# A change to a kernel

A Trainium2 kernel in raw Bass. Each change is traced through the code before it is run; then its result is given, and at the end why.

## The inputs

From the reference program:

~~~python
D_MODEL = 1024
BATCH = 1
SEQ = 1024
DEPTH = 1
ATTN_HEADS = 16
ATTN_KV_HEADS = 4
ATTN_HEAD_DIM = 64
ATTN_GROUPS = ATTN_HEADS // ATTN_KV_HEADS
ATTN_WIDTH = ATTN_HEADS * ATTN_HEAD_DIM
ATTN_KV_WIDTH = ATTN_KV_HEADS * ATTN_HEAD_DIM
WINDOW = 128
ATTN_BLOCK = 128
MLSTM_HEADS = 8
MLSTM_QK_DIM = 64
MLSTM_V_DIM = 128
MLSTM_QK_WIDTH = MLSTM_HEADS * MLSTM_QK_DIM
MLSTM_V_WIDTH = MLSTM_HEADS * MLSTM_V_DIM
MLSTM_CHUNK = 64
CONV_WIDTH = 4
FORGET_BIAS_LO = 3.0
FORGET_BIAS_HI = 6.0
M_INIT = -1e30
RMS_EPS = 1e-6
SPLIT_SIZES = (ATTN_WIDTH, ATTN_KV_WIDTH, ATTN_KV_WIDTH, ATTN_WIDTH,
               MLSTM_QK_WIDTH, MLSTM_QK_WIDTH, MLSTM_V_WIDTH, MLSTM_HEADS, MLSTM_HEADS,
               MLSTM_V_WIDTH, MLSTM_V_WIDTH, D_MODEL, D_MODEL)
SPLIT_IDX = tuple(sum(SPLIT_SIZES[:i + 1]) for i in range(len(SPLIT_SIZES) - 1))
PROJ_WIDTH = sum(SPLIT_SIZES)
F_GATE_OFFSET = sum(SPLIT_SIZES[:8])
kernel_name = 'hybrid_swa_sink_mlstm_gated_merge'
def setup_inputs(seed: int = 0) -> dict:
    key = jax.random.key(seed)
    ks = jax.random.split(key, 12)
    nrm = jax.random.normal
    x = nrm(ks[0], (BATCH, SEQ, D_MODEL), jnp.float32)
    norm_w = 1.0 + 0.02 * nrm(ks[1], (DEPTH, D_MODEL), jnp.float32)
    w_in = nrm(ks[2], (DEPTH, D_MODEL, PROJ_WIDTH), jnp.float32) * (D_MODEL ** -0.5)
    b_in = 0.01 * nrm(ks[3], (DEPTH, PROJ_WIDTH), jnp.float32)
    b_in = b_in.at[:, F_GATE_OFFSET:F_GATE_OFFSET + MLSTM_HEADS].add(
        jnp.linspace(FORGET_BIAS_LO, FORGET_BIAS_HI, MLSTM_HEADS, dtype=jnp.float32))
    attn_sinks = 0.5 * nrm(ks[4], (DEPTH, ATTN_HEADS), jnp.float32)
    conv_w = nrm(ks[5], (DEPTH, CONV_WIDTH, 2 * MLSTM_QK_WIDTH), jnp.float32) * (CONV_WIDTH ** -0.5)
    conv_b = 0.01 * nrm(ks[6], (DEPTH, 2 * MLSTM_QK_WIDTH), jnp.float32)
    mlstm_norm_w = 1.0 + 0.02 * nrm(ks[7], (DEPTH, MLSTM_V_WIDTH), jnp.float32)
    w_branch_attn = nrm(ks[8], (DEPTH, ATTN_WIDTH, D_MODEL), jnp.float32) * (ATTN_WIDTH ** -0.5)
    w_branch_mlstm = nrm(ks[9], (DEPTH, MLSTM_V_WIDTH, D_MODEL), jnp.float32) * (MLSTM_V_WIDTH ** -0.5)
    w_out = nrm(ks[10], (DEPTH, D_MODEL, D_MODEL), jnp.float32) * (D_MODEL ** -0.5)
    final_norm_w = 1.0 + 0.02 * nrm(ks[11], (D_MODEL,), jnp.float32)
    return {'x': x, 'norm_w': norm_w, 'w_in': w_in, 'b_in': b_in, 'attn_sinks': attn_sinks,
            'conv_w': conv_w, 'conv_b': conv_b, 'mlstm_norm_w': mlstm_norm_w,
            'w_branch_attn': w_branch_attn, 'w_branch_mlstm': w_branch_mlstm,
            'w_out': w_out, 'final_norm_w': final_norm_w}
def setup_inputs(seed=0):
    import zlib
    import numpy as np
    out = dict(_drawn_inputs(seed))
    spreads = {}
    factors = {'norm_w': 6.757,
     'attn_sinks': 200.0,
     'conv_b': 64.0,
     'mlstm_norm_w': 110.849,
     'final_norm_w': 22.621}
    for name, (base, spread) in spreads.items():
        noise = np.random.default_rng([zlib.crc32(name.encode()), seed]).standard_normal(out[name].shape)
        drawn = base * np.exp(spread * noise) if base else spread * noise
        out[name] = __import__('jax').numpy.asarray(drawn.astype(out[name].dtype))
    for name, factor in factors.items():
        out[name] = (out[name] * factor).astype(out[name].dtype)
    return out
~~~

## The kernel

This version passes the check below. Parts that the changes do not touch are left out, as marked.

~~~python
import concourse.bass as bass
from concourse import mybir
from contextlib import ExitStack
F32 = mybir.dt.float32
F32R = mybir.dt.float32r
BF16 = mybir.dt.bfloat16
I8 = mybir.dt.int8
ALU = mybir.AluOpType
ACT = mybir.ActivationFunctionType
AXX = mybir.AxisListType.X
ds = bass.ds
P = 128
D = 1024
T = 1024
KT = D // P
NB = T // P
HEADS, KV, HD = 16, 4, 64
GR = HEADS // KV
MH, MK, MV = 8, 64, 128
# ... lines 20 to 22 left out
BANK = 512
Q0, K0, V0, Z0 = 0, 1024, 1280, 1536
MQ0, MK0, MV0, MI0, MF0, MO0, MZ0, GA0, GM0 = 2560, 3072, 3584, 4608, 4616, 4624, 5648, 6672, 7696
R_Q, R_K, R_V, R_Z, R_MQ, R_MK, R_MV, R_O, R_MZ, R_GA, R_GM = 0, 8, 10, 12, 20, 24, 28, 36, 44, 52, 60
R_NORM, R_MNORM, R_CONVW, R_CONVB, ROWS = 68, 76, 84, 116, 124
S1, S2, S3, S4, S5 = 0, 5, 21, 37, 77
S6 = 85
TERMS = 3
MMS = 2 * KT * TERMS
# ... lines 32 to 37 left out
def later(i):
    return not (isinstance(i, int) and i == 0)
# ... lines 40 to 43 left out
def build(nc, x, norm_w, w_in, b_in, sinks, conv_w, conv_b, mnorm_w, wba, wbm, w_out, fnorm_w, out):
    ctx = ExitStack()
    with ctx:
        def sb(name, shape, dt=F32, stack=None):
            return (stack or ctx).enter_context(nc.sbuf_tensor(name, shape, dt))
        def sem(name):
            return ctx.enter_context(nc.semaphore(name))
# ... lines 51 to 55 left out
        ev = [sb(f"ev{s}", [P, T]) for s in range(2)]
        ident = sb("ident", [P, P])
        ident_b = sb("ident_b", [P, P], BF16)
        par = sb("par", [P, ROWS])
# ... lines 60 to 78 left out
        neg_max = sb("neg_max", [P, GR])
        sink_in = sb("sink_in", [P, GR])
        sink_exp = sb("sink_exp", [P, GR])
        row_sum = sb("row_sum", [P, GR])
        row_inv = sb("row_inv", [P, GR])
        tok_gate = sb("tok_gate", [P, NB, 4, 2])
# ... lines 85 to 87 left out
        den_inv = sb("den_inv", [P, NB, 2])
        def aliased(groups):
            made = []
            for g in groups:
# ... lines 92 to 119 stand in the diff
        parity_sel = pT_cur[0:MH, 1, :]
        (raw_q, raw_k, mq_pad, mk_T, v1, h_tok, gates, z_buf, tanh_buf, dmat, s_T, inter, k_w, state,
         c_heads, junk) = ml
        g_i, g_f, g_t1, g_t2, g_t3, g_t4, g_t5 = gt[:7]
        c_hi = gt[7]
        ps = ctx.enter_context(nc.psum_tensor("ps", [P, 8, BANK], F32))
        X = [4, 5, 6, 7]
        def dense_ps(t):
            return ps[:, 2 * slot(t):2 * slot(t) + 2, :].rearrange("p b n -> p (b n)")
        scr_a = nc.dram_tensor("branch_a_scratch", [KT, P, T], F32).ap()
        scr_g = nc.dram_tensor("tanh_gm_scratch", [KT, P, T], F32).ap()
# ... lines 131 to 136 left out
        tile_out = sem("tile_out")
# ... lines 138 to 147 left out
        g_log = sem("g_log")
        g_rows = sem("g_rows")
        g_exp = sem("g_exp")
        g_turned = sem("g_turned")
# ... lines 152 to 157 stand in the diff
        max_ready = sem("max_ready")
        exp_ready = sem("exp_ready")
        probs_ready = sem("probs_ready")
        probs_turned = sem("probs_turned")
        pT_ready = sem("pT_ready")
        pv_done = sem("pv_done")
        attn_ready = sem("attn_ready")
        z_tanh = sem("z_tanh")
        u_ready = sem("u_ready")
# ... lines 167 to 186 left out
        m_root = sem("m_root")
        m_h = sem("m_h")
        m_h_turned = sem("m_h_turned")
        mz_tanh = sem("mz_tanh")
# ... lines 191 to 200 stand in the diff
        mt_ready = sem("mt_ready")
        fn_in = sem("fn_in")
        x_again = [sem(f"x_again{s}") for s in range(2)]
        res_ready = sem("res_ready")
# ... lines 205 to 207 left out
        y_ready = sem("y_ready")
        y_out = [sem(f"y_out{s}") for s in range(2)]
        passed = sem("passed")
# ... lines 211 to 224 stand in the diff
            for row, src in ((R_Q, b_in[0:MI0]), (R_O, b_in[MO0:GM0 + D]), (R_NORM, norm_w),
                             (R_MNORM, mnorm_w), (R_CONVB, conv_b)):
                rows = src.shape[0] // P
                sp.dma_start(param_rows[row:row + rows, :], src.rearrange("(r n) -> r n", n=P)).then_inc(params_in, 16)
# ... lines 229 to 233 left out
            for i in range(4):
                sp.dma_start(xs[:, 2 * i:2 * i + 2, :], x_rows[:, 2 * i:2 * i + 2, :]).then_inc(x_in[i], 16)
# ... lines 236 to 238 left out
            def weights(t0, tiles):
                cols = [c if isinstance(c, int) else sp.snap(c) for _, _, c in tiles]
                need = [n if isinstance(n, int) else sp.snap(n) for n in (t0 + j - 1 for j, _, _ in tiles)]
                for (j, src, _), c, n in zip(tiles, cols, need):
                    until(sp, w_split, n)
                    sp.sem_inc(sp_passed, 1)
                    s = slot(S2 + j)
                    sp.dma_start(w_raw[:, s], src[:, :, ds(c, P)]).then_inc(w_in_sem[s], 16)
# ... lines 247 to 260 left out
                (8, w_cols, GM0 + 2 * P * p), (9, w_cols, GM0 + P + 2 * P * p)]))
            def branch_m_step(i):
                weights(S5 + 2 * i, [(0, wbm_cols, 2 * P * i), (1, wbm_cols, P + 2 * P * i)])
# ... lines 264 to 285 stand in the diff
                done = [value(2 * i + j + 1) for j in range(2)]
                rows = [value(2 * i + j) for j in range(2)]
                ahead = [value(2 * i + j + 2) for j in range(2)]
# ... lines 289 to 295 stand in the diff
                    sp.dma_start(out_rows[:, ds(rows[j], 1), :].rearrange("p a n -> p (a n)"), ev[j][:])\
                        .then_inc(y_out[j], 16)
            out_step(0)
# ... lines 299 to 306 left out
        def _(pool):
# ... lines 308 to 368 left out
        def _(pe):
            def dense(t, s, lo, hi, rhs_hi=hT_hi, rhs_lo=hT_lo, gate=None):
                for m in range(lo, hi):
# ... lines 372 to 380 left out
                    mm = nc.tensor.matmul(ps[:, 2 * s + b, :], w[:, k, :], r_[:, k, b * BANK:(b + 1) * BANK],
# ... lines 382 to 387 left out
            nc.tensor.transpose(ps[:, X[3], 0:ROWS], param_rows[0:ROWS, :], ident[0:ROWS, 0:ROWS]).then_inc(params_T, 1)
            for half in range(2):
                for k in range(KT):
# ... lines 391 to 396 left out
                    for j in range(4):
                        t = 4 * half + j
                        mm = nc.tensor.transpose(ps[:, k, j * P:(j + 1) * P], xs[:, t, k * P:(k + 1) * P], ident[:])
                    mm.then_inc(x_turned, 1)
# ... lines 401 to 404 left out
            for c in range(NB):
                mm = nc.tensor.transpose(ps[:, X[c // 4], (c % 4) * P:(c % 4 + 1) * P],
                                         g_t4[:, c * P:(c + 1) * P], ident[:])
            nc.tensor.matmul(ps[:, X[2], 0:PAIRS * NB], parity_sel,
# ... lines 409 to 411 left out
            pe.wait_ge(tile_out, S2 - 1)
            for n, (buf, t) in enumerate(((ev[1], 3), (ev[0], 4))):
                until(pe, tile_out, t + 1)
                for c in range(NB):
                    mm = nc.tensor.transpose(ps[:, X[2 * n + c // 4], (c % 4) * P:(c % 4 + 1) * P],
                                             buf[:, c * P:(c + 1) * P], ident[:])
# ... lines 418 to 444 stand in the diff
                            pe.wait_ge(tile_out, t0 + 2)
                        else:
# ... lines 447 to 461 stand in the diff
                            o = ps[64 * r:64 * r + 64, X[3], 0:2 * P]
                            mm = nc.tensor.matmul(o, v_head[:, m, :], pT_cur[:, r:GR:2, :], start=True, stop=(m == 0))
# ... lines 464 to 469 stand in the diff
                dense(S3 + 1 + 2 * i, 0, 0, MMS, u_hi, u_lo, gate=u_split)
            looped(pe, KT, branch_a_step)
            def mlstm_step(p):
                t0 = S4 + 10 * p
                for j in range(4):
                    dense(t0 + j, slot(S4 + j), 0, MMS)
                done = [0]
                def more(hi):
                    lo = done[0]
                    for j in range(6):
                        a, b = max(lo, j * MMS), min(hi, (j + 1) * MMS)
                        if a < b:
                            dense(t0 + 4 + j, slot(S4 + j), a - j * MMS, b - j * MMS)
                    done[0] = hi
                def turn_v(j):
                    pe.wait_ge(tile_out, t0 + 3 + j)
                    for c in range(NB):
                        mm = nc.tensor.transpose(ps[:, X[2 * j + c // 4], (c % 4) * P:(c % 4 + 1) * P],
                                                 ev[j][:, c * P:(c + 1) * P], ident[:])
                    mm.then_inc(m_v_turned, 1)
                if later(p):
                    pe.wait_ge(u_ready, KV + p)
# ... lines 492 to 499 left out
                for c in range(NB):
# ... lines 501 to 509 left out
                    mm = nc.tensor.transpose(ps[:, X[1], 2 * P:3 * P], mk_T[:, tok], ident[:])
# ... lines 511 to 556 left out
        def _(act):
            A = nc.scalar.activation
# ... lines 559 to 561 left out
            for half in range(2):
                for j in range(4):
# ... lines 564 to 567 left out
                    ins = A(ev[0][:], xs[:, t, :], ACT.Square, accum_out=sumsq[:, t:t + 1])
# ... lines 569 to 571 left out
            for half in range(2):
                for k in range(KT):
                    act.wait_ge(x_turned, KT * half + k + 1)
                    A(hT_hi[:, k, half * BANK:(half + 1) * BANK], ps[:, k, :], ACT.Copy,
                      scale=par[:, R_NORM + k:R_NORM + k + 1]).then_inc(hT_hi_ready, 1)
            act.wait_ge(tile_done, 1)
            A(g_i[0:8, :], dense_ps(0)[0:8, :], ACT.Identity, bias=gate_bias[0:8, :])
            A(g_f[0:8, :], dense_ps(0)[32:40, :], ACT.Identity, bias=gate_bias[32:40, :]).then_inc(tile_out, 1)
# ... lines 580 to 584 left out
            A(g_t1[0:8, :], g_t1[0:8, :], ACT.Ln, bias=1.0).then_inc(g_log, 1)
            for t in (1, 2):
                act.wait_ge(tile_done, t + 1)
                for half in range(2):
                    g = 2 * (t - 1) + half
                    for r in range(2):
                        ins = A(k_dup[64 * r:64 * r + 64, g, :], dense_ps(t)[64 * half:64 * half + 64, :], ACT.Identity,
                                bias=par[64 * half:64 * half + 64, R_K + t - 1:R_K + t])
                ins.then_inc(tile_out, 1)
                if t == 1:
# ... lines 595 to 598 left out
                    A(decay[:], g_f[0:8, :].rearrange("h (c n) -> h c n", n=P)[:, :, P - 1], ACT.Exp)
                    act.drain()
                    for q in range(PAIRS):
                        ins = A(decay_rows[:, q, :], decay[:], ACT.Copy, scale=pair_mask[:, q, 0:1])
# ... lines 603 to 609 stand in the diff
                A(ev[t % 2][:], dense_ps(t), ACT.Identity, bias=par[:, R_V + t - 3:R_V + t - 2]).then_inc(tile_out, 1)
            def attention_step(g):
# ... lines 612 to 618 stand in the diff
                        act.wait_ge(u_ready, g)
                    else:
                        act.wait_ge(v_turned, 2)
# ... lines 622 to 645 stand in the diff
                z_tile(1)
            looped(act, KV, attention_step)
            act.wait_ge(u_ready, KV)
            act.wait_ge(pv_done, KV * NB)
            for k in range(KT):
                A(u_hi[:, k, :], U[:, k, :], ACT.Copy).then_inc(u_hi_ready, 1)
            def branch_a_step(i):
# ... lines 653 to 655 left out
                A(ev[0][:], dense_ps(S3), ACT.Tanh, scale=0.5, bias=par_half[:, ds(R_GA + i, 1)]).then_inc(tile_out, 1)
                act.wait_ge(tile_done, t0 + 2)
                until(act, branch_a_out, 16 * i)
                A(ev[1][:], dense_ps(S3 + 1), ACT.Copy).then_inc(tile_out, 1)
                act.wait_ge(branch_a, i + 1)
                act.dma_start(scr_a[ds(i, 1)].rearrange("a p n -> p (a n)"), ev[1][:]).then_inc(branch_a_out, 16)
            looped(act, KT, branch_a_step)
            def mlstm_step(p):
                t0 = S4 + 10 * p
                for j, (raw, row) in enumerate(((raw_q, R_MQ), (raw_k, R_MK))):
                    act.wait_ge(tile_done, t0 + 1 + j)
                    A(raw[:, 3:], dense_ps(S4 + j), ACT.Identity, bias=par[:, ds(row + p, 1)]).then_inc(tile_out, 1)
# ... lines 668 to 671 left out
                def v_tile(j):
# ... lines 673 to 677 left out
                    A(ev[j][:], dense_ps(S4 + j), ACT.Identity, bias=par[:, ds(R_MV + j + 2 * p, 1)]).then_inc(tile_out, 1)
# ... lines 679 to 714 left out
                for c in range(NB):
# ... lines 716 to 718 left out
                    for j in range(2):
                        ins = A(dmat[:, j, :], ps[:, X[0], j * P:(j + 1) * P], ACT.Exp, bias=tok_gate[:, c, 0, j:j + 1])
                    ins.then_inc(m_decay, 1)
                    if c:
                        act.wait_ge(m_state, 8 * p + c)
                        for j in range(2):
                            ins = A(inter[:, j, :], ps[:, X[3], j * (MV + 1):(j + 1) * (MV + 1)], ACT.Copy,
                                    scale=tok_gate[:, c, 1, j:j + 1])
                        ins.then_inc(m_inter, 1)
# ... lines 728 to 743 left out
            for k in range(KT):
                act.wait_ge(u_ready, KV + (k // 2) + 1)
                A(hT_hi[:, k, :], U[:, k, :], ACT.Copy).then_inc(u_hi_ready, 1)
            def branch_m_step(i):
                for j in range(2):
                    act.wait_ge(tile_done, S5 + 1 + j + 2 * i)
                    if not later(i):
                        act.wait_ge(gm_out[j], 16 * PAIRS)
                    else:
# ... lines 753 to 760 stand in the diff
            act.wait_ge(merged_ready, KT)
            act.wait_ge(tile_done, S6)
            def token_tile(n, j):
                A(mt_hi[j], merged[:, :, ds(P * n, P)], ACT.Copy).then_inc(mt_hi_ready, 1)
# ... lines 765 to 767 left out
            def out_step(i):
                for j in range(2):
                    act.wait_ge(tile_done, S6 + 1 + 2 * i + j)
                    if later(i):
                        act.wait_ge(y_out[j], 16 * i)
                    A(ev[j][:], dense_ps(S6 + j), ACT.Copy, scale=0.5).then_inc(tile_out, 1)
                    if not (isinstance(i, int) and i == NB // 2 - 1):
                        token_tile(2 * (i + 1) + j, j)
                    act.wait_ge(res_ready, 2 * i + j + 1)
                    A(squares, ev[j][:], ACT.Square, accum_out=sumsq[:, j:j + 1]).then_inc(res_sumsq, 1)
# ... lines 778 to 784 left out
        def _(dve):
            V = nc.vector
            for half in range(2):
                cols = rstd[:, 4 * half:4 * half + 4]
                dve.wait_ge(x_sumsq, half + 1)
                V.tensor_scalar(cols, sumsq[:, 4 * half:4 * half + 4], 1.0 / D, EPS, ALU.mult, ALU.add).then_inc(x_var, 1)
# ... lines 791 to 793 left out
                for j in range(4):
                    t = 4 * half + j
                    ins = V.tensor_scalar(xs[:, t, :], xs[:, t, :], rstd[:, t:t + 1], None, ALU.mult)
                ins.then_inc(x_norm, 1)
            for half in range(2):
                for k in range(KT):
                    part = slice(half * BANK, (half + 1) * BANK)
# ... lines 801 to 823 left out
            V.tensor_tensor(chunks(logf), chunks(g_t4[0:8, :]),
                            chunks(b_)[:, :, P - 1:P].to_broadcast([MH, NB, P]), ALU.add).then_inc(g_rows, 1)
            V.tensor_copy(c_hi[0:8, :], b_)
            dve.drain()
            V.tensor_tensor(c_split[32:40, :], b_, c_hi[0:8, :].bitcast(F32), ALU.subtract)
            V.tensor_copy(c_split[0:8, :], c_hi[0:8, :].bitcast(F32))
            for n in range(2):
                dve.wait_ge(v_turned, n + 1)
                for b in range(2):
                    ins = V.tensor_copy(v_tok[:, 4 * b:4 * b + 4, n * P:(n + 1) * P],
                                        ps[:, X[2 * n + b], :].rearrange("p (c n) -> p c n", n=P))
                ins.then_inc(v_ready, 1)
# ... lines 836 to 852 stand in the diff
                    dve.drain()
                    V.tensor_reduce(row_max[:], pr[:], AXX, ALU.max)
                    dve.drain()
                    sink = sink_tab[:, ds(GR * g, GR)]
                    V.scalar_tensor_tensor(row_max[:], row_max[:], HD ** -0.5, sink, ALU.mult, ALU.max)
                    dve.drain()
                    V.tensor_tensor(sink_in[:], sink, row_max[:], ALU.subtract)
                    V.tensor_scalar(neg_max[:], row_max[:], -1.0, None, ALU.mult).then_inc(max_ready, 1)
                def normalise(n):
                    pr = probs[n % 2]
                    dve.wait_ge(exp_ready, NB * g + n + 1)
                    V.tensor_tensor(row_inv[:], row_sum[:], sink_exp[:], ALU.add)
# ... lines 865 to 869 left out
                    V.tensor_tensor(pr[:], pr[:], row_inv[:].unsqueeze(2).to_broadcast([P, GR, P]), ALU.mult)\
                        .then_inc(probs_ready, 1)
                def select(n):
                    dve.wait_ge(probs_turned, NB * g + n + 1)
                    if n:
                        dve.wait_ge(pv_done, NB * g + n)
                    src = ps[:, X[2], :].rearrange("p (h n) -> p h n", n=P)
                    ins = V.tensor_tensor(pT_cur[:], src, cur_T[:].unsqueeze(1).to_broadcast([P, GR, P]), ALU.mult)
                    if n:
# ... lines 879 to 888 stand in the diff
                    V.scalar_tensor_tensor(silu_z[:, j, :], ev[j][:], 1.0, silu_z[:, j, :], ALU.add, ALU.mult)
# ... lines 890 to 900 stand in the diff
                dve.wait_ge(u_hi_ready, k + 1)
                V.tensor_tensor(u_lo[:, k, :], U[:, k, :], u_hi[:, k, :].bitcast(F32), ALU.subtract).then_inc(u_split, 1)
            def branch_a_step(i):
                dve.wait_ge(tile_out, S3 + 2 + 2 * i)
                V.scalar_tensor_tensor(ev[1][:], ev[0][:], 1.0, ev[1][:], ALU.add, ALU.mult).then_inc(branch_a, 1)
# ... lines 906 to 910 left out
            for r in range(2):
                V.memset(mq_pad[64 * (1 - r):64 * (1 - r) + 64, r, :], 0.0)
            def mlstm_step(p):
# ... lines 914 to 921 stand in the diff
                    V.tensor_scalar(c_heads[:, j, :], c_split[:], head_col[:, ds(2 * p + j, 1)], None, ALU.mult)
                dve.drain()
                V.tensor_scalar(tok_gate[:, :, 1, :], tok_gate[:, :, 1, :], 0.5 * MK ** -0.5, None, ALU.mult)
                V.tensor_scalar(pair_norm[:], pair_norm[:], 0.25, None, ALU.mult).then_inc(m_tabs, 1)
                for j, (raw, dst) in enumerate(((raw_q, z_buf), (raw_k, mk_T))):
                    dve.wait_ge(tile_out, t0 + 1 + j)
                    tap = lambda n: par[:, ds(R_CONVW + 8 * n + 4 * j + p, 1)]
                    V.tensor_scalar(dst[:], raw[:, 3:T + 3], tap(3), par[:, ds(R_CONVB + 4 * j + p, 1)], ALU.mult, ALU.add)
                    for n in range(3):
                        dve.drain()
                        ins = V.scalar_tensor_tensor(dst[:], raw[:, n:T + n], tap(n), dst[:], ALU.mult, ALU.add)
                    ins.then_inc(m_conv, 1)
                    dve.wait_ge(m_tanh, 2 * p + j + 1)
                    if j == 0:
                        for r in range(2):
                            rows = slice(64 * r, 64 * r + 64)
                            ins = V.scalar_tensor_tensor(mq_pad[rows, r, :], tanh_buf[rows, :], 1.0, z_buf[rows, :],
                                                         ALU.add, ALU.mult)
                    else:
                        ins = V.scalar_tensor_tensor(mk_T[:], tanh_buf[:], 1.0, mk_T[:], ALU.add, ALU.mult)
                    ins.then_inc(m_qk, 1)
                for j in range(2):
                    dve.wait_ge(m_v_turned, 2 * p + j + 1)
                    for b in range(2):
                        ins = V.tensor_copy(v1[:, 4 * b:4 * b + 4, j, 0:MV],
                                            ps[:, X[2 * j + b], :].rearrange("p (c n) -> p c n", n=P))
                    ins.then_inc(m_v_ready, 1)
# ... lines 949 to 954 left out
                for c in range(NB):
# ... lines 956 to 959 left out
                    for j in range(2):
                        ins = V.tensor_scalar(k_w[:, j, :], ps[:, X[1], 2 * P + MK * j:2 * P + MK * (j + 1)],
# ... lines 962 to 970 left out
                    else:
# ... lines 972 to 974 left out
                        V.tensor_tensor(h_c, num, inter[:].rearrange("p j n -> p (j n)"), ALU.add).then_inc(m_state, 1)
# ... lines 976 to 986 left out
                V.tensor_scalar(rstd[:], sumsq[:], 1.0 / MV, EPS, ALU.mult, ALU.add).then_inc(m_var, 1)
# ... lines 988 to 993 left out
                V.tensor_tensor(hv, hv, rstd[:].unsqueeze(2).to_broadcast([P, 2 * NB, MV]), ALU.mult).then_inc(m_h, 1)
                dve.wait_ge(m_h_turned, p + 1)
                for j in range(2):
                    for b in range(2):
                        part = slice(b * BANK, (b + 1) * BANK)
                        ins = V.scalar_tensor_tensor(U[:, ds(j + 2 * p, 1), part].rearrange("p a n -> p (a n)"),
                                                     ps[:, X[2 * j + b], :], pair_norm[:, j:j + 1], gates[:, j, part],
                                                     ALU.mult, ALU.mult)
                ins.then_inc(u_ready, 1)
            looped(dve, PAIRS, mlstm_step)
            dve.drain()
# ... lines 1005 to 1016 stand in the diff
                    row = ds(2 * i + j, 1)
                    dve.wait_ge(wo_hi_ready, 2 * i + j + 1)
                    V.tensor_tensor(wo_lo[:, row, :], wo_raw[:, row, :], wo_hi[:, row, :].bitcast(F32), ALU.subtract)\
                        .then_inc(wo_split, 1)
            looped(dve, KT // 2, branch_m_step)
            def token_tile(n, j):
                dve.wait_ge(mt_hi_ready, n + 1)
                V.tensor_tensor(mt_lo[j], merged[:, :, ds(P * n, P)], mt_hi[j].bitcast(F32), ALU.subtract).then_inc(mt_ready, 1)
            token_tile(0, 0)
            token_tile(1, 1)
            dve.wait_ge(fn_in, 16)
            def out_step(i):
# ... lines 1029 to 1035 stand in the diff
                    dve.wait_ge(res_sumsq, 2 * i + j + 1)
                    V.tensor_scalar(r, sumsq[:, j:j + 1], 1.0 / D, EPS, ALU.mult, ALU.add).then_inc(res_var, 1)
                    dve.wait_ge(res_root, 2 * i + j + 1)
                    V.reciprocal(r, r)
                    dve.drain()
                    V.scalar_tensor_tensor(ev[j][:], ev[j][:], r, fnw, ALU.mult, ALU.mult).then_inc(y_ready, 1)
# ... lines 1042 to 1045 left out
def kernel(x, norm_w, w_in, b_in, attn_sinks, conv_w, conv_b, mlstm_norm_w, w_branch_attn, w_branch_mlstm,
           w_out, final_norm_w):
# ... lines 1048 to 1050 left out
    ins = {"x": x[0], "norm_w": norm_w[0], "w_in": w_in[0], "b_in": b_in[0], "attn_sinks": attn_sinks[0],
# ... lines 1052 to 1064 left out
~~~

## The check

Each version is built for the chip and then run in the instruction-level simulator with its race detector on. The run must end, and the outputs must be finite and agree with the reference within bounds. A version can fail by a data race, a semaphore race, a deadlock, NaN or inf, wrong values, a read of memory that it has not written, or a refusal by the build. The simulator fills memory that was never written with NaN and refuses most reads of bytes that still belong to an earlier tile.

## Change 1, to the kernel above

~~~diff
--- before.py
+++ after.py
@@ -92,28 +92,28 @@
                 with ExitStack() as st:
                     made.append([sb(*a, stack=st) for a in g])
             return made
-        (gate_T, c_split), (th_gm,) = aliased([
-            [("gate_T", [P, NB, P]), ("c_split", [40, T])],
-            [("th_gm", [P, 2, T])]])
-        ctx.enter_context(nc.sbuf_tensor("hold_gates", [P, 2, T], F32))
+        (gate_T, c_split), (th0,) = aliased([
+            [("gate_T", [P, NB, 4, MH]), ("c_split", [40, T])],
+            [("th0", [P, T])]])
+        ctx.enter_context(nc.sbuf_tensor("hold_gates", [P, 5, 2 * P], F32))
         (xs,), gt, (U,), (wo_hi,) = aliased([
             [("xs", [P, NB, T])],
             [(f"gt{i}", [P, T]) for i in range(7)] + [("gt_r", [P, T], F32R)],
             [("U", [P, KT, T])],
             [("wo_hi", [P, KT, T], F32R)]])
         ctx.enter_context(nc.sbuf_tensor("hold_u", [P, KT, T], F32))
-        att, (u_hi, u_lo), ml, (merged, wo_lo), (_, wo_raw) = aliased([
-            [("k_dup", [P, KV, T]), ("v_tok", [P, NB, KV * HD]), ("k_pad", [P, 2, T]), ("v_head", [P, NB, HD]),
-             ("q_T", [P, 2, T]), ("attn_T", [P, 2, T]), ("silu_z", [P, 2, T]),
+        att, (u_hi, u_lo), ml, (merged, wo_lo, th1), (_, wo_raw) = aliased([
+            [("k_dup", [P, KV, T]), ("v_tok", [P, NB, KV * HD]), ("k_hi", [P, T], F32R), ("k_lo", [P, T], F32R), ("v_head", [P, NB, HD]),
+             ("q_split", [P, GR, T], F32R), ("silu_z", [P, 2, T]),
              ("probs0", [P, GR, P]), ("probs1", [P, GR, P]), ("pT_cur", [P, GR, P]), ("pT_prev", [P, GR, P])],
             [("u_hi", [P, KT, T], F32R), ("u_lo", [P, KT, T], F32R)],
             [("raw_q", [P, T + 3]), ("raw_k", [P, T + 3]), ("mq_pad", [P, 2, T]), ("mk_T", [P, T]),
              ("v1", [P, NB, 2, MV + 1]), ("h_tok", [P, NB, 2, MV + 1]), ("gates", [P, 2, T]), ("z_buf", [P, T]),
              ("tanh_buf", [P, T]), ("dmat", [P, 2, P]), ("s_T", [P, 2, P]), ("inter", [P, 2, MV + 1]),
              ("k_w", [P, 2, MK]), ("state", [P, MV + 1]), ("c_heads", [40, 2, T], F32R), ("junk", [P, MV])],
-            [("merged", [P, KT, T]), ("wo_lo", [P, KT, T], F32R)],
+            [("merged", [P, KT, T]), ("wo_lo", [P, KT, T], F32R), ("th1", [P, T])],
             [("under_merged", [P, KT, T]), ("wo_raw", [P, KT, T])]])
-        k_dup, v_tok, k_pad, v_head, q_T, attn_T, silu_z, probs0, probs1, pT_cur, pT_prev = att
+        k_dup, v_tok, k_hi, k_lo, v_head, q_split, silu_z, probs0, probs1, pT_cur, pT_prev = att
         probs = [probs0, probs1]
         param_rows = pT_prev[:, 0, :]
         ones8 = pT_cur[0:MH, 0, :]
@@ -152,6 +152,8 @@
         g_ready = sem("g_ready")
         v_turned = sem("v_turned")
         v_ready = sem("v_ready")
+        q_hi_ready = sem("q_hi_ready")
+        q_split_ready = sem("q_split_ready")
         kv_head_ready = sem("kv_head_ready")
         scores_done = sem("scores_done")
         cur_copied = sem("cur_copied")
@@ -191,10 +193,10 @@
         mz_used = sem("mz_used")
         gm_ready = sem("gm_ready")
         gm_out = [sem(f"gm_out{s}") for s in range(2)]
-        wo_in = sem("wo_in")
+        wo_in = [sem(f"wo_in{s}") for s in range(2)]
         wo_hi_ready = sem("wo_hi_ready")
         wo_split = sem("wo_split")
-        merged_in = sem("merged_in")
+        merged_in = [sem(f"merged_in{s}") for s in range(2)]
         th_in = [sem(f"th_in{s}") for s in range(2)]
         merged_ready = sem("merged_ready")
         mt_hi_ready = sem("mt_hi_ready")
@@ -211,14 +213,16 @@
         sp_passed = sem("sp_passed")
         mt_hi = [hT_hi[:, s, :].rearrange("p (k n) -> p k n", k=KT) for s in range(2)]
         mt_lo = [hT_lo[:, s, :].rearrange("p (k n) -> p k n", k=KT) for s in range(2)]
-        x_tile = th_gm
+        th_gm = [th0, th1]
         fnw = w_raw[:, 0].rearrange("p k n -> p (k n)")
         squares = w_raw[:, 1].rearrange("p k n -> p (k n)")
+        both_blocks = ps[:, X[0]:X[1] + 1, :].rearrange("p b (h w n) -> p (b h) w n", h=2, w=2)
         block = ctx.enter_context(nc.Block())
         w_cols = w_in.rearrange("(k p) n -> p k n", p=P)
         wba_cols = wba.rearrange("(k p) n -> p k n", p=P)
         wbm_cols = wbm.rearrange("(k p) n -> p k n", p=P)
         x_rows = x.rearrange("(t p) d -> p t d", p=P)
+        wo_rows = w_out.rearrange("(k p) n -> p k n", p=P)
         out_rows = out.rearrange("(t p) d -> p t d", p=P)
         @block.sync
         def _(sp):
@@ -264,22 +268,23 @@
                 if not later(i):
                     sp.wait_ge(u_split, KT + 1)
                     sp.wait_ge(branch_a_out, 16 * KT)
-                    sp.dma_start(merged[:], scr_a.rearrange("k p n -> p k n")).then_inc(merged_in, 16)
-                    sp.dma_start(wo_raw[:], w_out.rearrange("(k p) n -> p k n", p=P)).then_inc(wo_in, 16)
                 rows = [2 * i + j if isinstance(i, int) else sp.snap(2 * i + j) for j in range(2)]
                 used = [2 * i + j - 1 if isinstance(i, int) else sp.snap(2 * i + j - 1) for j in range(2)]
                 for j in range(2):
                     if later(i):
-                        sp.wait_ge(merged_ready, used[j])
+                        sp.wait_ge(wo_split, used[j])
                     else:
                         sp.wait_ge(gm_out[j], 16 * PAIRS)
-                    sp.dma_start(th_gm[:, j, :], scr_g[ds(rows[j], 1)].rearrange("a p n -> p (a n)")).then_inc(th_in[j], 16)
+                    sp.dma_start(th_gm[j][:], scr_g[ds(rows[j], 1)].rearrange("a p n -> p (a n)")).then_inc(th_in[j], 16)
+                    row = ds(rows[j], 1)
+                    sp.dma_start(merged[:, row, :], scr_a[row].rearrange("a p n -> p a n")).then_inc(merged_in[j], 16)
+                    sp.dma_start(wo_raw[:, row, :], wo_rows[:, row, :]).then_inc(wo_in[j], 16)
             looped(sp, KT // 2, branch_m_step)
             sp.wait_ge(w_split, S6)
             sp.dma_start(fnw, fnorm_w.partition_broadcast(P)).then_inc(fn_in, 16)
             sp.wait_ge(merged_ready, KT)
             for j in range(2):
-                sp.dma_start(x_tile[:, j, :], x_rows[:, j, :]).then_inc(x_again[j], 16)
+                sp.dma_start(th_gm[j][:], x_rows[:, j, :]).then_inc(x_again[j], 16)
             def out_step(i):
                 last = isinstance(i, int) and i == NB // 2 - 1
                 value = lambda v: v if isinstance(v, int) else sp.snap(v)
@@ -289,7 +294,7 @@
                 if not last:
                     for j in range(2):
                         sp.wait_ge(res_ready, done[j])
-                        sp.dma_start(x_tile[:, j, :], x_rows[:, ds(ahead[j], 1), :].rearrange("p a n -> p (a n)"))\
+                        sp.dma_start(th_gm[j][:], x_rows[:, ds(ahead[j], 1), :].rearrange("p a n -> p (a n)"))\
                             .then_inc(x_again[j], 16)
                 for j in range(2):
                     sp.wait_ge(y_ready, done[j])
@@ -418,27 +423,27 @@
                 mm.then_inc(v_turned, 1)
             pe.wait_ge(v_ready, 2)
             def scores(n):
-                for b, at in ((0, n), (1, n - 1)):
-                    if at < 0:
-                        continue
-                    for j in range(2):
-                        mm = nc.tensor.matmul(ps[:, X[b], 2 * j * P:2 * (j + 1) * P], q_T[:, j, n * P:(n + 1) * P],
-                                              k_pad[:, :, at * P:(at + 1) * P], start=True, stop=True)
+                first = max(n - 1, 0)
+                for h in range(GR):
+                    o = ps[:, X[h // 2], (h % 2) * 2 * P + (P if n == 0 else 0):(h % 2 + 1) * 2 * P]
+                    for part in (k_hi, k_lo):
+                        mm = nc.tensor.matmul(o, q_split[:, h, n * P:(n + 1) * P], part[:, first * P:(n + 1) * P],
+                                              start=(part is k_hi), stop=(part is k_lo))
                 return mm
             def attention_step(g):
                 t0 = S2 + 4 * g
                 dense(t0, 1, 0, MMS)
                 dense(t0 + 1, 0, 0, MMS)
                 done = [0]
-                def z_tiles(n):
-                    hi = 2 * MMS * (n + 1) // (NB + 1)
+                def z_tiles(hi):
                     lo = done[0]
                     for j in range(2):
                         a, b = max(lo, j * MMS), min(hi, (j + 1) * MMS)
                         if a < b:
                             dense(t0 + 2 + j, 1 - j, a - j * MMS, b - j * MMS)
                     done[0] = hi
-                for n in range(NB + 1):
+                z_tiles(lead)
+                for n in range(NB + 2):
                     if n < NB:
                         if n == 0:
                             pe.wait_ge(kv_head_ready, g + 1)
@@ -447,15 +452,9 @@
                             pe.wait_ge(cur_copied, NB * g + n)
                             pe.wait_ge(max_ready, NB * g + n)
                         scores(n).then_inc(scores_done, 1)
-                    if n >= 1:
-                        pe.wait_ge(probs_ready, NB * g + n)
-                        for h in range(GR):
-                            mm = nc.tensor.transpose(ps[:, X[2], h * P:(h + 1) * P], probs[(n - 1) % 2][:, h, :], ident[:])
-                        mm.then_inc(probs_turned, 1)
-                    z_tiles(n)
-                    if n >= 1:
-                        m = n - 1
-                        pe.wait_ge(pT_ready, NB * g + n)
+                    if n >= 2:
+                        m = n - 2
+                        pe.wait_ge(pT_ready, NB * g + m + 1)
                         if m >= 1:
                             pe.wait_ge(attn_ready, NB * g + m)
                         for r in range(2):
@@ -464,6 +463,14 @@
                             if m:
                                 mm = nc.tensor.matmul(o, v_head[:, m - 1, :], pT_prev[:, r:GR:2, :], start=False, stop=True)
                         mm.then_inc(pv_done, 1)
+                    if 1 <= n <= NB:
+                        pe.wait_ge(probs_ready, NB * g + n)
+                        for h in range(GR):
+                            mm = nc.tensor.transpose(ps[:, X[2], h * P:(h + 1) * P], probs[(n - 1) % 2][:, h, :], ident[:])
+                        mm.then_inc(probs_turned, 1)
+                    if n <= NB:
+                        z_tiles(lead + (2 * MMS - lead) * (n + 1) // (NB + 1))
+            lead = 16
             looped(pe, KV, attention_step)
             def branch_a_step(i):
                 dense(S3 + 2 * i, 1, 0, MMS)
@@ -603,7 +610,9 @@
                     ins.then_inc(g_exp, 1)
             act.wait_ge(g_turned, 1)
             for b in range(2):
-                A(gate_T[:, 4 * b:4 * b + 4, :].rearrange("p c n -> p (c n)"), ps[:, X[b], :], ACT.Copy)
+                for c in range(4):
+                    A(gate_T[:, 4 * b + c], ps[:, X[b], c * P:(c + 1) * P].rearrange("p (q h) -> p q h", h=32)[:, :, 0:MH],
+                      ACT.Copy)
             A(decay_tab[:].rearrange("p a b -> p (a b)"), ps[:, X[2], 0:PAIRS * NB], ACT.Copy).then_inc(g_ready, 1)
             for t in (3, 4):
                 act.wait_ge(tile_done, t + 1)
@@ -612,7 +621,12 @@
                 t0 = S2 + 4 * g
                 for j in range(2):
                     act.wait_ge(tile_done, t0 + 1 + j)
-                    A(q_T[:, j, :], dense_ps(S2 + j), ACT.Identity, bias=par[:, ds(R_Q + j + 2 * g, 1)]).then_inc(tile_out, 1)
+                    for r in range(2):
+                        rows = slice(64 * r, 64 * r + 64)
+                        A(q_split[0:64, 2 * j + r, :], dense_ps(S2 + j)[rows, :], ACT.Identity,
+                          bias=par[rows, ds(R_Q + j + 2 * g, 1)]).then_inc(q_hi_ready, 1)
+                    act.wait_ge(q_split_ready, GR * g + 2 * j + 2)
+                    act.sem_inc(tile_out, 1)
                 def z_tile(j):
                     act.wait_ge(tile_done, t0 + 3 + j)
                     if later(g):
@@ -622,24 +636,22 @@
                     A(silu_z[:, j, :], dense_ps(S2 + j), ACT.Identity, bias=par[:, ds(R_Z + j + 2 * g, 1)]).then_inc(tile_out, 1)
                     act.drain()
                     A(ev[j][:], silu_z[:, j, :], ACT.Tanh, scale=0.5).then_inc(z_tanh, 1)
-                for n in range(NB + 1):
+                for n in range(NB + 2):
                     if n < NB:
                         pr = probs[n % 2]
                         act.wait_ge(scores_done, NB * g + n + 1)
                         if n >= 2:
                             act.wait_ge(probs_turned, NB * g + n - 1)
-                        A(pr[:].rearrange("p h n -> p (h n)"), ps[:, X[0], :], ACT.Copy).then_inc(cur_copied, 1)
+                        A(pr[:], both_blocks[:, :, 1, :], ACT.Copy).then_inc(cur_copied, 1)
                         act.wait_ge(max_ready, NB * g + n + 1)
                         for h in range(GR):
                             A(pr[:, h, :], pr[:, h, :], ACT.Exp, scale=HD ** -0.5, bias=neg_max[:, h:h + 1],
                               accum_out=row_sum[:, h:h + 1])
                         A(sink_exp[:], sink_in[:], ACT.Exp).then_inc(exp_ready, 1)
-                    if n >= 1:
-                        m = n - 1
-                        act.wait_ge(pv_done, NB * g + n)
-                        if m == 0 and later(g):
-                            act.wait_ge(u_ready, g)
-                        A(attn_T[:, :, m * P:(m + 1) * P], ps[:, X[3], 0:2 * P].rearrange("p (j n) -> p j n", j=2),
+                    if n >= 2:
+                        m = n - 2
+                        act.wait_ge(pv_done, NB * g + m + 1)
+                        A(U[:, ds(2 * g, 2), m * P:(m + 1) * P], ps[:, X[3], 0:2 * P].rearrange("p (j n) -> p j n", j=2),
                           ACT.Copy).then_inc(attn_ready, 1)
                     if n == 5:
                         z_tile(0)
@@ -753,8 +765,8 @@
                         act.wait_ge(merged_ready, 2 * i + j - 1)
                     A(ev[j][:], dense_ps(S5 + j), ACT.Copy).then_inc(tile_out, 1)
                     if not later(i) and j == 0:
-                        act.wait_ge(wo_in, 16)
                         act.wait_ge(u_split, 2 * KT)
+                    act.wait_ge(wo_in[j], 16 * (i + 1))
                     row = ds(2 * i + j, 1)
                     A(wo_hi[:, row, :], wo_raw[:, row, :], ACT.Copy).then_inc(wo_hi_ready, 1)
             looped(act, KT // 2, branch_m_step)
@@ -836,17 +848,24 @@
             def attention_step(g):
                 dve.drain()
                 until(dve, pv_done, NB * g)
-                for r in range(2):
-                    V.tensor_copy(k_pad[64 * r:64 * r + 64, r, :],
-                                  k_dup[64 * r:64 * r + 64, ds(g, 1), :].rearrange("p a n -> p (a n)"))
+                k_g = k_dup[:, ds(g, 1), :].rearrange("p a n -> p (a n)")
+                V.tensor_copy(k_hi[:], k_g)
+                dve.drain()
+                V.tensor_tensor(k_lo[:], k_g, k_hi[:].bitcast(F32), ALU.subtract)
                 V.tensor_copy(v_head[:], v_tok[:, :, ds(HD * g, HD)]).then_inc(kv_head_ready, 1)
+                for h in range(GR):
+                    j, r = divmod(h, 2)
+                    rows = slice(64 * r, 64 * r + 64)
+                    dve.wait_ge(q_hi_ready, GR * g + h + 1)
+                    V.scalar_tensor_tensor(q_split[64:128, h, :], dense_ps(S2 + j)[rows, :], par[rows, ds(R_Q + j + 2 * g, 1)],
+                                           q_split[0:64, h, :].bitcast(F32), ALU.add, ALU.subtract).then_inc(q_split_ready, 1)
                 def combine(n):
                     pr = probs[n % 2]
                     dve.wait_ge(cur_copied, NB * g + n + 1)
                     dve.sem_inc(passed, 1)
                     if n:
                         V.copy_predicated(pr[:], from_prev[:].unsqueeze(1).to_broadcast([P, GR, P]),
-                                          ps[:, X[1], :].rearrange("p (h n) -> p h n", n=P))
+                                          both_blocks[:, :, 0, :])
                     else:
                         V.copy_predicated(pr[:], from_prev[:].unsqueeze(1).to_broadcast([P, GR, P]),
                                           neg_col[:].unsqueeze(1).to_broadcast([P, GR, P]))
@@ -879,10 +898,11 @@
                         ins = V.tensor_tensor(pT_prev[:], src, prev_T[:].unsqueeze(1).to_broadcast([P, GR, P]), ALU.mult)
                     ins.then_inc(pT_ready, 1)
                 for n in range(NB + 1):
+                    if n < NB:
+                        combine(n)
                     if n >= 1:
                         select(n - 1)
                     if n < NB:
-                        combine(n)
                         normalise(n)
                 for j in range(2):
                     dve.wait_ge(z_tanh, 2 * g + j + 1)
@@ -890,11 +910,9 @@
                 dve.drain()
                 dve.wait_ge(attn_ready, NB * (g + 1))
                 for j in range(2):
-                    ins = V.tensor_tensor(U[:, ds(j + 2 * g, 1), :].rearrange("p a n -> p (a n)"), attn_T[:, j, :],
-                                          silu_z[:, j, :], ALU.mult)
+                    u_j = U[:, ds(j + 2 * g, 1), :].rearrange("p a n -> p (a n)")
+                    ins = V.tensor_tensor(u_j, u_j, silu_z[:, j, :], ALU.mult)
                 ins.then_inc(u_ready, 1)
-            for r in range(2):
-                V.memset(k_pad[64 * (1 - r):64 * (1 - r) + 64, r, :], 0.0)
             looped(dve, KV, attention_step)
             dve.drain()
             for k in range(KT):
@@ -914,8 +932,7 @@
                 t0 = S4 + 10 * p
                 dve.drain()
                 dve.wait_ge(tile_out, t0 + 1)
-                gate_v = gate_T[:].rearrange("p c (q h) -> p c q h", h=32)
-                V.tensor_copy(tok_gate[:], gate_v[:, :, :, ds(2 * p, 2)])
+                V.tensor_copy(tok_gate[:], gate_T[:, :, :, ds(2 * p, 2)])
                 V.tensor_copy(pair_decay[:], decay_tab[:, ds(p, 1), :].rearrange("p a c -> p (a c)"))
                 V.tensor_copy(pair_norm[:], par[:, ds(R_MNORM + 2 * p, 2)])
                 for j in range(2):
@@ -1005,12 +1022,12 @@
             for k in range(KT):
                 dve.wait_ge(u_hi_ready, KT + k + 1)
                 V.tensor_tensor(hT_lo[:, k, :], U[:, k, :], hT_hi[:, k, :].bitcast(F32), ALU.subtract).then_inc(u_split, 1)
-            dve.wait_ge(merged_in, 16)
             def branch_m_step(i):
                 for j in range(2):
                     dve.wait_ge(th_in[j], 16 * (i + 1))
+                    dve.wait_ge(merged_in[j], 16 * (i + 1))
                     dve.wait_ge(tile_out, S5 + 1 + 2 * i + j)
-                    V.scalar_tensor_tensor(ev[j][:], th_gm[:, j, :], 1.0, ev[j][:], ALU.add, ALU.mult)
+                    V.scalar_tensor_tensor(ev[j][:], th_gm[j][:], 1.0, ev[j][:], ALU.add, ALU.mult)
                     dve.drain()
                     row = merged[:, ds(2 * i + j, 1), :].rearrange("p a n -> p (a n)")
                     V.tensor_tensor(row, row, ev[j][:], ALU.add).then_inc(merged_ready, 1)
@@ -1029,7 +1046,7 @@
                 for j in range(2):
                     dve.wait_ge(x_again[j], 16 * (i + 1))
                     dve.wait_ge(tile_out, S6 + 1 + 2 * i + j)
-                    V.tensor_tensor(ev[j][:], ev[j][:], x_tile[:, j, :], ALU.add).then_inc(res_ready, 1)
+                    V.tensor_tensor(ev[j][:], ev[j][:], th_gm[j][:], ALU.add).then_inc(res_ready, 1)
                     if not (isinstance(i, int) and i == NB // 2 - 1):
                         token_tile(2 * (i + 1) + j, j)
                     r = rstd[:, j:j + 1]
~~~

### Trace

1. Hunks in order.
 - Allocation: `gate_T` becomes [P,8,4,8]. `th_gm` splits into `th0` (gates region) and `th1` (after `wo_lo`). `k_pad`, `q_T` and `attn_T` give way to `k_hi`, `k_lo` and `q_split`.
 - Semaphores: `q_hi_ready` and `q_split_ready` are new; `wo_in` and `merged_in` become pairs.
 - Views: `both_blocks` over banks 4 and 5, and `wo_rows`.
 - SP: `merged` and `wo_raw` load per row, the later wait moves to `wo_split`, and x tiles land in `th_gm[j]`.
 - PE: scores per head in two terms, PV lags by two, z work gets `lead`.
 - ACT: compact gate copy, q split, attention copied into `U`, `wo_in[j]`.
 - DVE: k split, q low part, `combine` moved ahead of `select`, in-place `U`, k_pad memset removed, per-row merged waits.

2. Space. Gates: gate_T 1024 B + c_split 4096 B = 5120 B; `hold_gates` is 5·256·4 = 5120 B. That region shrinks by 3072 B. The large region's maximum was att at 67584 B and is now 32768+32768+4096 = 69632 B. Net use falls by 1024 B.

3. `th1` occupies bytes 65536 to 69632 of the large region, over the tail of `pT_prev`, the last bytes of `c_heads`, and `junk`. SP first writes it after `sp.wait_ge(u_split, KT + 1)`, and DVE reaches that count only after the last mLSTM step. `th0` overlies gate_T and part of c_split, whose printed readers sit in the mLSTM steps. The same wait covers both.

4. Scores. For n=0, h=1: bank 4, columns 384 to 512, k columns 0 to 128. For n=3, h=2: bank 5, columns 0 to 256, k columns 256 to 512. Do the start flags spoil a neighbour in the bank? h=0 completes hi then lo before h=1's start clears the bits, and the clear leaves data alone, as the Trainium skill's PSUM page states. The values stand. Contracting 128 partitions gives (q_hi+q_lo)·k_hi, then the same with k_lo, since `k_dup` holds the head in both halves. In `both_blocks`, b steps 512 and h steps 256, so (b h) is one stride; w=1 is current, w=0 previous. For n=0 the unwritten w=0 is not read, since `neg_col` is used.

5. Attention cycle at n=1. PE: scores(1), which needs `max_ready` 1, then transposes of block 0 on `probs_ready` 1. DVE: combine(1) needs `cur_copied` 2, and ACT supplies it from `scores_done` 2. Then select(0) needs `probs_turned` 1. At n=2, PE runs scores(2), then PV(0) on `pT_ready` 1, which DVE gives in its iteration 1. ACT's `pv_done` 1 comes after its exp of block 2. At the end, PE n=9 does PV(7) on `pT_ready` 8, given by DVE at n=8. No circular wait appears.

6. Reuse inside that cycle. `row_sum` is rewritten after `max_ready` n+1, which follows normalise(n-1) on DVE. `neg_max` and `sink_in` are rewritten after `cur_copied` n+1, which follows ACT's exps of n-1. Bank X[2] is overwritten at n after `pT_ready` n-1. Bank X[3] is held by `attn_ready`. Probs buffers wait for `probs_turned` n-1. `pT_cur` waits `pv_done` n. Each has its line.

7. q path, group 0, sync and banks. ACT writes head 0 from rows 0:64, then head 1 from rows 64:128. DVE reads rows 0:64 after `q_hi_ready` 1 while ACT may read rows 64:128 of the same banks. Those are different quadrants, so no collision arises. `act.wait_ge(q_split_ready, GR * g + 2 * j + 2)` precedes `act.sem_inc(tile_out, 1)`, so the slot is released only after both readers.

8. q path, operand legality. The instruction is `V.scalar_tensor_tensor(q_split[64:128, h, :], dense_ps(S2 + j)[rows, :], par[rows, ds(R_Q + j + 2 * g, 1)], q_split[0:64, h, :].bitcast(F32), ...)`.
 - h=0: r=0, rows 0:64. in0 is PSUM, the pointer scalar is SBUF from partition 0, in1 is SBUF from partition 0. Equal starts.
 - h=1: `divmod(1, 2)` gives j=0, r=1, rows 64:128. The scalar `par[64:128]` is SBUF from partition 64; in1 `q_split[0:64]` is SBUF from partition 0. The starts differ.
 Is this merely slow? The hang condition needs two SBUF tensor inputs, and here one tensor is in PSUM, so no hang follows. But the Trainium skill's VectorE page says the back end compares start partitions of the SBUF inputs of `scalar_tensor_tensor`, pointer scalar included, and refuses with NCC_IBIR297 when they differ. The exemption is for a pointer scalar in PSUM; `par` comes from `sb(...)`. The `ds` index moves only the column, so partition 64 is static. Heads 1 and 3 both break the rule.

9. Does any other new two-input operation break it? `k_lo` from `k_g` and `k_hi` starts at 0 in both; the `U` product starts at 0 in both. ACT's q copy reads PSUM rows 64:128 with a bias on those rows and only the output moves, so the DVE rule does not touch it.

10. Attention into `U`. ACT writes rows 2g and 2g+1 at n=2, where xs and gt once stood. DVE's gate-table work precedes `kv_head_ready`, PE's transposes precede the scores, and ACT is past `scores_done`. DVE multiplies in place after `attn_ready` 8(g+1). This stays ordered on the printed lines.

11. Gate copy: source [P,4,8] from 32-wide groups, destination `gate_T[:, 4b+c]` [P,4,8]; `ds(2p,2)` reaches heads 0 to 7. Shapes match.

12. Merge loads. At i=1, j=0, SP waits `wo_split` 1, which follows DVE's read of `th_gm[0]`, its `merged_in[0]` wait and ACT's `wo_in[0]` wait. One transfer is in flight per semaphore. i=3, j=1 waits `wo_split` 6, produced at step i=2. wo_lo lies over wo_raw row by row, and each DMA names new rows. No cycle or overlap. x tiles follow `merged_ready` 8.

13. Weighing. Schedules, buffers and arithmetic all trace clean. The one fault is the operand pair in step 8, which is certain for every odd head and is met at the build, before any simulation. The forecast is that the build refuses the kernel over the SBUF start partitions of the q low-part instruction.

Verdict before the run: the build refuses it (chance of passing: 14 in 100).

### Result

The version passed the check.

## Why change 1 passed

A near version failed with a semaphore race:

~~~text
SemaphoreRace: SP (I-356) increments semaphore 170:wo_in0 from 16 to 32 and is not ordered after Activation (I-4890)'s wait for it >= 16, which can be met by SP (I-309) (incremented it to 16) and also by this update: on hardware the wait may pass after either.
~~~

From that version to this one:

~~~diff
--- before.py
+++ after.py
@@ -273,5 +273,5 @@
                 for j in range(2):
                     if later(i):
-                        sp.wait_ge(merged_ready, used[j])
+                        sp.wait_ge(wo_split, used[j])
                     else:
                         sp.wait_ge(gm_out[j], 16 * PAIRS)
~~~

It could most easily have broken in the per-row merge loads. SP reuses `wo_in[j]`, `merged_in[j]` and `th_gm[j]` on every trip, so each new DMA must follow every wait on the previous one, or the increments that the wait counted.

`sp.wait_ge(wo_split, used[j])` secures that. For i=1, j=0, `used[0]` is 1. DVE gives `wo_split` 1 only after `wo_hi_ready` 1, which ACT gives by the copy behind its `act.wait_ge(wo_in[j], 16 * (i + 1))`. Earlier in DVE's queue stand the waits on `th_in[0]` and `merged_in[0]`, and the read of `th_gm[0]` followed by `dve.drain()`. At i=3, j=1 the value is 6, given by row 5, the previous row of parity 1.

The near version waited for `merged_ready` instead. DVE increments that after the merge sum, before it waits for `wo_hi_ready`. It shows that `th_gm[0]` and `merged_in[0]` are finished with, but says nothing of ACT's `wo_in[0]` wait. The message names this: SP's increment of `wo_in0` from 16 to 32 is not ordered after Activation's wait for 16.

The deciding rule is the message's: an increment must be ordered after any earlier wait that it could also meet, or after the increments that the wait counted.

On a chip. No chip run of this version is shown, and a pass in the simulator leaves that open.

The trace in hindsight. Step 8 went wrong. It read `par[rows, ds(R_Q + j + 2 * g, 1)]` at partition 64 against `q_split[0:64, h, :]` at partition 0 and called a build refusal certain. The operand starts are right, and the skill's VectorE page does say that the compiler back end refuses such a `scalar_tensor_tensor` with NCC_IBIR297. The result disagrees: the check's build accepted it.

What was assumed is that the check's build applies that test; nothing printed shows it. Whether the back end of the page would accept the instruction is not run. The step's other half holds: with one tensor in PSUM there are not two SBUF tensor inputs, so the page's hang condition is not met.

Step 12 closed the risk that the near version exposed, with the right values 1 and 6, but named it only briefly. The byte totals of step 2 recount correctly. Step 3 is wrong in a detail: `pT_prev` takes the last 2048 of the att group's 67584 bytes, from 65536, so `th1` lies over all of it and not only its tail; the wait that the step cites covers the whole overlap. Step 13 then ranked a page's compiler rule above every traced order.

To carry over. When a whole load becomes per-row loads on reused semaphores, check that the issuer's wait follows every engine's wait on each of them, or the increments that such a wait counted, not only the last read of one buffer. A back-end refusal quoted from a page is not certain for a check whose build is not shown to apply it.
